# Forward pass of a transformer mixing several attention and convolution layers

A Trainium2 kernel in Tile, and a series of changes to it. Each change is traced through the code, then its result is given.

The kernel keeps the 256-token residual stream in `h` as 128 partitions by 8 column blocks, and runs memory, convolution, attention, feed-forward and gating layers over it. `fm` and `tm` stream weights from DRAM in chunks of up to 2048 columns, split each into a high and a low F32R part, and accumulate three matmul passes per k tile in two `acc` slots of PSUM. An `evac` callback then scales, normalises or activates each finished accumulator on VectorE and ScalarE, and `add_h` feeds the next layer's squares and split inputs. Tile derives all semaphores from the reads and writes of the tiles, and each tag's slots pass from one tile to the next when the earlier tile's last access is done.

## The inputs

The reference program's inputs, by name, type and shape:

~~~text
x: float32 [1, 256, 1024]
p: float32 [2, 1, 256, 256]
w_in: float32 [2, 1024, 2664]
attn_norm: float32 [2, 1024]
mla_q_norm: float32 [2, 384]
mla_w_uq: float32 [2, 384, 576]
mla_kv_norm: float32 [2, 256]
mla_w_ukv: float32 [2, 256, 768]
rel_bias: float32 [32, 5]
w_o: float32 [2, 1024, 1024]
ffn_norm: float32 [2, 1024]
w_gate: float32 [2, 1024, 2816]
w_up: float32 [2, 1024, 2816]
w_down: float32 [2, 2816, 1024]
ple_norm: float32 [2, 1024]
w_ple_gate: float32 [2, 1024, 1024]
w_ple_proj: float32 [2, 256, 1024]
final_norm: float32 [1024]
mem_2: float32 [1, 256, 1024]
mix_norm_2: float32 [2, 1024]
a_w_in_2: float32 [1, 1024, 2560]
a_conv_w_2: float32 [1, 3, 768]
b_w_in_2: float32 [1, 1024, 1060]
b_q_gain_2: float32 [1, 64]
kv_norm_2: float32 [1024]
w_kv_shared_2: float32 [1024, 768]
k_gain_2: float32 [3, 64]
cmp_pos_2: float32 [2, 32, 64]
cmp_w1_2: float32 [2, 2048, 256]
cmp_w2_2: float32 [2, 256, 64]
rel_bias_2: float32 [32, 12]
mem_norm_2: float32 [1024]
mem_w_kv_2: float32 [2, 1024, 512]
mem_q_gain_2: float32 [2, 64]
mem_k_gain_2: float32 [2, 64]
w_out_2: float32 [2, 1024, 1024]
mlp_norm_2: float32 [2, 1024]
w_up_2: float32 [2, 1024, 4096]
w_down_2: float32 [2, 4096, 1024]
~~~

## The kernel

This version passes the check below. Parts that the changes do not touch are left out, as marked.

~~~python
import math
from contextlib import ExitStack
import numpy as np
import concourse.bass as bass
import concourse.tile as tile
from concourse import mybir
from concourse._compat import with_exitstack
F32 = mybir.dt.float32
F32R = mybir.dt.float32r
AF = mybir.ActivationFunctionType
OP = mybir.AluOpType
AX = mybir.AxisListType
S = 256
EPS = 1e-6
NEG = -1e30
CHUNK = 2048
def rng(*spans):
    return np.concatenate([np.arange(a, b) for a, b in spans])
def fm_chunks(kt, mt):
    out = []
    pairs = max(1, CHUNK // (kt * 256))
    if kt * 256 <= CHUNK:
# ... lines 23 to 34 left out
def tm_chunks(kt, n):
    g = max(1, CHUNK // n)
    return [(k, min(g, kt - k)) for k in range(0, kt, g)]
def pack_fm(w, cols=None):
    if cols is not None:
        w = w[:, cols]
    kt, mt = w.shape[0] // 128, w.shape[1] // 128
    parts = []
    for m, nm, k, nk in fm_chunks(kt, mt):
        b = w[k * 128:(k + nk) * 128, m * 128:(m + nm) * 128]
        parts.append(b.reshape(nk, 128, nm * 128).transpose(1, 0, 2).reshape(-1))
    return np.concatenate(parts)
def pack_tm(w, cols=None):
    if cols is not None:
        w = w[:, cols]
    kt, n = w.shape[0] // 128, w.shape[1]
    parts = []
    for k, nk in tm_chunks(kt, n):
        b = w[k * 128:(k + nk) * 128]
        parts.append(b.reshape(nk, 128, n).transpose(1, 0, 2).reshape(-1))
    return np.concatenate(parts)
def cols_of(v, n):
    return np.ascontiguousarray(v.reshape(n, 128).T)
O_CQ, O_CKV, O_KR, O_DQ, O_DK, O_DV, O_IQ, O_IK, O_IW, O_SQ, O_SK, O_SV = (
    0, 384, 640, 672, 992, 1056, 1120, 1632, 1696, 1704, 2024, 2344)
def win_cols():
    h = lambda o, i, n=1: (o + 64 * i, o + 64 * (i + n))
    krs = ((O_KR + 16, O_KR + 32), (O_KR, O_KR + 16))
    spans = [
        h(O_IK, 0), h(O_IK, 0), h(O_IQ, 0, 8),
        (O_CQ, O_CQ + 384), (O_CKV, O_CKV + 256),
        h(O_SK, 4), (O_KR, O_KR + 32), *krs,
        h(O_SQ, 4), h(O_DQ, 4),
        h(O_SK, 0, 2), h(O_SQ, 0, 2), h(O_SK, 2, 2), h(O_SQ, 2, 2),
        h(O_DQ, 0, 4), h(O_DK, 0), h(O_DK, 0),
    ]
    return rng(*spans)
def uq_cols():
    out = []
    for h in range(6):
        o = 96 * h
        nope = [(o, o + 64)]
        rope = [(o + 64, o + 96), (o + 80, o + 96), (o + 64, o + 80)]
        out += nope + rope if h % 2 == 0 else rope + nope
    return rng(*out)
MIX_ROWS = rng((0, 384), (384, 640), (640, 704), (960, 1024), (704, 960))
def nsa_pairs(base=0):
    return rng(*[s for i in range(6) for s in ((base + 64 * i, base + 64 * i + 64),
                                              (base + 64 * (6 + i), base + 64 * (6 + i) + 64))])
def bucket(d, mx):
    f = np.maximum(d, 1).astype(np.float32)
    big = 16 + (np.log(f / np.float32(16)) / np.float32(math.log(mx / 16)) * np.float32(16)).astype(np.int32)
    return np.where(d < 16, d, np.minimum(big, 31))
class Consts:
    def __init__(self):
        self.at, self.parts, self.n = {}, [], 0
    def add(self, name, a):
        a = np.asarray(a, np.float32)
        full = np.zeros((128, a.shape[1]), np.float32)
        full[:a.shape[0]] = a
        self.at[name] = (self.n, a.shape[1])
        self.parts.append(full)
        self.n += a.shape[1]
    def array(self):
        return np.concatenate(self.parts, axis=1)
# ... lines 100 to 118 left out
def hot_tables():
    c = Consts()
    d = np.maximum(255 - np.arange(384), 0)
    c.add("hot1", bucket(d, 128)[None, :] == np.arange(32)[:, None])
    c.add("hot2", bucket(d, 1024)[None, :] == np.arange(32)[:, None])
    return c
# ... lines 125 to 141 left out
CT = const_tables()
HT = hot_tables()
NT = nsa_tables()
class Gains:
    def __init__(self):
        self.at, self.parts, self.n = {}, [], 0
    def add(self, name, a):
        self.at[name] = (self.n, a.shape[1])
        self.parts.append(a)
        self.n += a.shape[1]
# ... lines 152 to 200 left out
def host_arrays(I):
    A = {}
# ... lines 203 to 247 left out
class Net:
    def __init__(self, ctx, tc, A):
        self.tc, self.nc, self.A = tc, tc.nc, A
        self.specs = specs()
        pool = lambda name, bufs=1, **kw: ctx.enter_context(tc.tile_pool(name=name, bufs=bufs, **kw))
        P = bass.MemoryType.PSUM
        self.keep = pool("keep")
        self.wp = pool("wp", 3)
        self.xp = pool("xp")
        self.tmp = pool("tmp", 2)
        self.dram = pool("dram", space=bass.MemoryType.DRAM)
        self.pacc = pool("pacc", 2, space=P)
# ... lines 260 to 262 left out
    def consts(self):
        nc, k = self.nc, self.keep
        self.h = k.tile([128, 8, S], F32, name="h")
        nc.sync.dma_start(self.h, self.A["xt"])
        g = self.gains_at
        self.gt = k.tile([128, self.ng], F32, name="gt")
        nc.scalar.dma_start(self.gt, self.A["gains"])
        self.c = k.tile([128, CT.n], F32, name="cst")
# ... lines 271 to 274 left out
        r = k.tile([128, 4, 128], F32R, name="cr")
# ... lines 276 to 280 left out
        o = k.tile([128, 2, 128], F32, name="ones")
# ... lines 282 to 284 left out
        e = k.tile([128, 2], F32, name="eps")
# ... lines 286 to 288 left out
    def gain(self, name, j=0, n=1):
        a = self.gains_at[name][0]
        return self.gt[:, a + j:a + j + n]
    def chunk(self, spec, off, n):
        nc = self.nc
        src = self.A[spec]
        st = self.wp.tile([128, CHUNK], F32, tag="ws", name="ws", bufs=2)
        nc.sync.dma_start(st[:, :n], bass.AP(tensor=src.tensor, offset=src.offset + off, ap=[[n, 128], [1, n]]))
        H = self.wp.tile([128, CHUNK], F32R, tag="wh", name="wh")
        L = self.wp.tile([128, CHUNK], F32R, tag="wl", name="wl")
        nc.scalar.copy(H[:, :n], st[:, :n])
        nc.vector.tensor_tensor(L[:, :n], st[:, :n], H[:, :n], op=OP.subtract)
        return H, L
    def fm(self, spec, x, evac, N=S):
        nc = self.nc
        _, kt, cols = self.specs[spec]
        mt = cols // 128
        xH, xL = x
        off, acc = 0, {}
        for m0, nm, k0, nk in fm_chunks(kt, mt):
            n = nk * nm * 128
            H, L = self.chunk(spec, off, n)
            off += 128 * n
            for m in range(m0, m0 + nm, 2):
                w = min(2, m0 + nm - m)
                if k0 == 0:
                    acc[m] = self.pacc.tile([128, 2, S], F32, tag="acc", name="acc")
                for k in range(nk):
                    for j in range(w):
                        a = k * nm * 128 + (m - m0 + j) * 128
                        for p, (wt, xt) in enumerate(((H, xH), (H, xL), (L, xH))):
                            nc.tensor.matmul(acc[m][:, j, :N], wt[:, a:a + 128], xt[:, k0 + k, :N],
                                             start=(k0 + k == 0 and j == 0 and p == 0),
                                             stop=(k0 + k == kt - 1 and p == 2), skip_group_check=True)
                if k0 + nk == kt:
                    evac(m, w, acc.pop(m)[:, :w, :N])
    def tm(self, spec, x, evac):
# ... lines 326 to 329 left out
        acc = [self.pacc.tile([128, 512], F32, tag="acc", name="acc") for _ in range(2)]
        for k0, nk in tm_chunks(kt, cols):
            n = nk * cols
            H, L = self.chunk(spec, off, n)
            off += 128 * n
            for k in range(nk):
                for b in range(2):
                    for p, (wt, xt) in enumerate(((H, xH), (H, xL), (L, xH))):
                        nc.tensor.matmul(acc[b][:, :cols], xt[:, k0 + k, b * 128:(b + 1) * 128],
                                         wt[:, k * cols:(k + 1) * cols], start=(k0 + k == 0 and p == 0),
                                         stop=(k0 + k == kt - 1 and p == 2))
        for b in range(2):
            evac(b, acc[b][:, :cols])
    def xpair(self, kt, tag="x", pool=None):
        pool = pool or self.xp
        return (pool.tile([128, kt, S], F32R, tag=tag + "H", name=tag + "H"),
                pool.tile([128, kt, S], F32R, tag=tag + "L", name=tag + "L"))
    def split(self, x, sl, src, gain=None):
        nc = self.nc
        H, L = x[0][:, sl], x[1][:, sl]
        if gain is None:
            nc.scalar.copy(H, src)
            nc.vector.tensor_tensor(L, src, H, op=OP.subtract)
        else:
            nc.scalar.activation(H, src, AF.Copy, scale=gain)
            nc.vector.scalar_tensor_tensor(L, src, gain, H, op0=OP.mult, op1=OP.subtract)
    def rsqrt(self, out, src, scale, eps=None):
        nc = self.nc
        nc.scalar.activation(out, src, AF.Ln, bias=(eps if eps is not None else self.eps)[:src.shape[0]], scale=scale)
        nc.scalar.activation(out, out, AF.Exp, scale=-0.5)
    def bank(self, pool=None, tag="s"):
        pool = pool or self.ps
        return pool.tile([128, 512], F32, tag=tag, name="bk")
    def squares(self, src, acc, first):
        nc = self.nc
        if first:
            nc.gpsimd.tensor_tensor(acc, src, src, op=OP.mult)
        else:
            q = self.tmp.tile([128, 2, S], F32, tag="sq", name="sq", bufs=1)
            nc.gpsimd.tensor_tensor(q, src, src, op=OP.mult)
            nc.gpsimd.tensor_tensor(acc, acc, q, op=OP.add)
    def rstd_of(self, acc, n, name, tokens=False):
        nc = self.nc
        bk = self.bank()
        for j in range(2):
            nc.tensor.matmul(bk[:, :S], self.ones, acc[:, j], start=(j == 0), stop=(j == 1))
        rs = self.keep.tile([128, S], F32, tag="rs", name=name, bufs=2)
        self.rsqrt(rs, bk[:, :S], 1.0 / n)
        if not tokens:
            return rs
        bt = self.bank()
        for b in range(2):
            for j in range(2):
                nc.tensor.matmul(bt[:, 2 * b:2 * b + 2], acc[:, j, b * 128:(b + 1) * 128], self.ones[:, :2],
                                 start=(j == 0), stop=(j == 1))
        rt = self.keep.tile([128, 4], F32, tag="rt", name=name + "t", bufs=2)
        self.rsqrt(rt, bt[:, :4], 1.0 / n)
        return rs, rt
    def start_norm(self, *gains):
        self.nacc = self.tmp.tile([128, 2, S], F32, tag="nacc", name="nacc", bufs=1)
        self.nx = [(self.xpair(8, t), g) for g, t in gains]
        return [x for x, _ in self.nx]
    def norm_pair(self, j):
        for x, g in self.nx:
            for k in (2 * j, 2 * j + 1):
                self.split(x, k, self.h[:, k], self.gain(g, k))
        self.squares(self.h[:, 2 * j:2 * j + 2], self.nacc, j == 0)
    def add_h(self, m, w, ps):
        nc = self.nc
        assert w == 2
        nc.vector.tensor_tensor(self.h[:, m:m + 2], self.h[:, m:m + 2], ps, op=OP.add)
        self.norm_pair(m // 2)
    def bc(self, rs, n):
        return rs[:, None, :].to_broadcast([128, n, S])
    def head_norm(self, out, src, gain, eighth=False):
        nc = self.nc
        n, N = src.shape[1], src.shape[2]
        q = self.tmp.tile([128, 2, S], F32, tag="hn", name="hn")[:, :n, :N]
        nc.scalar.activation(q, src, AF.Square)
        bk = self.bank().rearrange("p (a s) -> p a s", a=2)[:, :n, :N]
        for j in range(n):
# ... lines 411 to 416 left out
    def row_heads(self, pool, heads, score, values, out, scale=1.0, causal=True, gates=None, first=True, last=True):
        nc = self.nc
        wid = (128, 256) if causal else (256, 256)
        W = S + wid[0]
        off = (S, 0)
        q0 = (0, S - wid[0])
        for h in heads:
            mx = pool.tile([128, 2], F32, tag="mx", name="mx", bufs=4)
            sm = pool.tile([128, 2], F32, tag="sm", name="sm", bufs=4)
            bk = self.bank()
            pw = pool.tile([128, W], F32, tag="pw", name="pw", bufs=4)
            pT = pool.tile([128, W], F32, tag="pT", name="pT", bufs=4)
            for qb in (1, 0):
                score(h, qb, bk[:, off[qb]:off[qb] + wid[qb]])
            if causal:
                for qb in (1, 0):
                    nc.vector.tensor_reduce(mx[:, qb:qb + 1], bk[:, off[qb]:off[qb] + wid[qb]], axis=AX.X, op=OP.max,
                                            negate=True)
            else:
                nc.vector.tensor_reduce(mx[:, ::-1], bk.rearrange("p (a s) -> p a s", a=2), axis=AX.X, op=OP.max,
                                        negate=True)
            if scale != 1.0:
                nc.vector.tensor_scalar(mx, mx, scale, None, op0=OP.mult)
            for qb in (1, 0):
                nc.scalar.activation(pw[:, off[qb]:off[qb] + wid[qb]], bk[:, off[qb]:off[qb] + wid[qb]], AF.Exp,
                                     bias=mx[:, qb:qb + 1], scale=scale, accum_out=sm[:, qb:qb + 1])
            nc.vector.reciprocal(sm, sm)
            for qb in (1, 0):
                r = pw[:, off[qb]:off[qb] + wid[qb]]
                if gates is not None:
                    nc.vector.tensor_scalar(r, r, sm[:, qb:qb + 1], gates(h, qb), op0=OP.mult, op1=OP.mult)
                else:
                    nc.vector.tensor_scalar(r, r, sm[:, qb:qb + 1], None, op0=OP.mult)
            bt = self.bank(self.pt, "t")
            for kb in (0, 1):
                for qb in range(2):
                    if wid[qb] > 128 * kb:
                        a = S * kb + qb * 128 - q0[kb]
                        nc.tensor.transpose(bt[:, a:a + 128], pw[:, off[qb] + kb * 128:off[qb] + kb * 128 + 128],
                                            self.ident)
            self.flip = not self.flip
            (nc.scalar.copy if self.flip else nc.vector.tensor_copy)(pT, bt[:, :W])
            for kb in (0, 1):
                nc.tensor.matmul(out(h)[:, q0[kb]:], values(h, kb), pT[:, S * kb:S * kb + S - q0[kb]],
                                 start=(first and kb == 0), stop=(last and kb == 1), skip_group_check=True)
    flip = False
    def bias_tiles(self, pool, hot, rel, nh):
        nc = self.nc
        rt = pool.tile([32, nh], F32, name="rel")
        nc.scalar.dma_start(rt, self.A[rel])
        bk = self.bank()
        nc.tensor.matmul(bk[:nh, :384], rt, hot, start=True, stop=True)
        vec = pool.tile([16, 384], F32, name="vec")
        nc.vector.tensor_copy(vec[:nh], bk[:nh, :384])
        d = self.dram.tile([nh, 384], F32, name="toep" + rel)
        nc.scalar.dma_start(d, vec[:nh])
        return d
    def load_bias(self, pool, tag, d, nh):
        nc = self.nc
        bH = pool.tile([128, nh, S], F32R, tag=tag + "H", name="bH")
        bL = pool.tile([128, nh, S], F32R, tag=tag + "L", name="bL")
        for a in range(0, nh, 2):
            n = min(2, nh - a)
            st = self.tmp.tile([128, 2, S], F32, tag="gu", name="bst", bufs=3)
            nc.scalar.dma_start(st[:, :n], bass.AP(tensor=d.tensor, offset=d.offset + a * 384,
                                                   ap=[[1, 128], [384, n], [1, S]]))
            nc.scalar.copy(bH[:, a:a + n], st[:, :n])
            nc.vector.tensor_tensor(bL[:, a:a + n], st[:, :n], bH[:, a:a + n], op=OP.subtract)
        return bH, bL
    def add_bits(self, out, bits, stop=True):
        self.nc.tensor.matmul(out, self.negI, bits, start=False, stop=stop, skip_group_check=True)
    def attention1(self, i, x):
        nc, acc = self.nc, self.nacc
        with ExitStack() as ctx:
            pool = ctx.enter_context(self.tc.tile_pool(name=f"at{i}", bufs=1))
            mix = self.xpair(8, "m", pool)
            rs, rt = self.rstd_of(acc, 1024, "rs", tokens=True)
            tile_ = lambda n, name, dt=F32: pool.tile([128, n, S], dt, name=name)
            ikq = tile_(5, "ikq")
            cqr, ckr = self.xpair(3, "cq", pool), self.xpair(2, "ck", pool)
            csq = pool.tile([128, 5, S], F32, tag="q6", name="csq")
            yx = tile_(2, "yx")
            sk, sq, dq, dk = tile_(2, "sk"), tile_(2, "sq"), tile_(2, "dq"), tile_(1, "dk")
            rs2 = pool.tile([128, S], F32, name="rs2")
            nc.gpsimd.tensor_tensor(rs2, rs, rs, op=OP.mult)
            def scaled(out, ps, f=None):
                if f is None:
                    nc.vector.tensor_tensor(out, ps, self.bc(rs, ps.shape[1]), op=OP.mult)
                else:
                    nc.vector.scalar_tensor_tensor(out, ps, f, self.bc(rs, ps.shape[1]), op0=OP.mult, op1=OP.mult)
            def lora(j, ps):
                x_, k, name = (cqr, j, "cq") if j < 3 else (ckr, j - 3, "ckv")
                self.split(x_, k, ps, self.gain(f"{name}{i}", k))
                nc.scalar.activation(csq[:, j], ps, AF.Square)
            def evac_in(m, w, ps):
                if m < 4:
# ... lines 513 to 532 left out
            vt = pool.tile([128, 2, 384], F32, name="vt")
            iw = pool.tile([128, 2, 8], F32, name="iw")
            def evac_tm(b, ps):
                nc.vector.tensor_scalar(iw[:, b], ps[:, :8], rt[:, 2 * b:2 * b + 1], 0.125 * 8 ** -0.5,
                                        op0=OP.mult, op1=OP.mult)
                nc.scalar.activation(vt[:, b], ps[:, 8:], AF.Copy, scale=rt[:, 2 * b:2 * b + 1])
            self.fm(f"win{i}", x, evac_in)
            self.tm(f"wtm{i}", x, evac_tm)
# ... lines 541 to 548 left out
            def score(h, qb, out):
                n = 128 * (qb + 1)
                r = 64 if h == 4 else 64 * (h % 2)
                nc.tensor.matmul(out, dqh(h)[:, qb * 128:qb * 128 + 128], dk[r:r + 64, 0, :n], start=True, stop=False,
                                 skip_group_check=True)
                for b in (bH, bL):
                    nc.tensor.matmul(out, self.revR, b[:, h, 256 - n:], start=False, stop=False,
                                     skip_group_check=True)
                self.add_bits(out, drop[:, qb, :n])
            for hs, slot in (((0, 1), 3), ((2, 3), 4), ((4,), 5)):
                o = self.po.tile([128, S], F32, tag="o", name="o")
# ... lines 560 to 567 left out
    def after_lora(self, i, pool, rs, rs2, rt, csq, cqr, ckr, ikq):
# ... lines 569 to 573 left out
        r = pool.tile([128, 2, S], F32, name="rlr")
# ... lines 575 to 578 left out
        self.tabq = pool.tile([128, 2, S], F32, name="tabq")
# ... lines 580 to 587 left out
        t = pool.tile([128, 4], F32, name="rkt")
# ... lines 589 to 593 left out
    def top_keys(self, pool, ikq, iw):
        nc = self.nc
        isc = pool.tile([128, 2, S], F32, name="isc")
        drop = pool.tile([128, 2, S], F32R, name="drop")
        full = pool.tile([128, S], F32, name="cfull")
        nc.gpsimd.memset(full[:, :128], 0.0)
        nc.gpsimd.tensor_copy(full[:, 128:], self.cc("cbits"))
        for qb in (1, 0):
            n = 128 * (qb + 1)
            for g in ((0, 2), (1, 3), (4, 6), (5, 7)):
# ... lines 604 to 608 left out
                rl = self.tmp.tile([128, 2, S], F32, tag="gu", name="rl", bufs=3)[:, :, :n]
# ... lines 610 to 618 left out
            for r in range(8):
                m8 = pool.tile([128, 8], F32, tag="m8", name="m8", bufs=2)
                nc.vector.max(out=m8, in_=v)
                nc.vector.match_replace(out=v, in_to_replace=m8, in_values=v, imm_value=-3e38)
            nc.vector.scalar_tensor_tensor(drop[:, qb, :n], v, -2e38, full[:, 256 - n:], op0=OP.is_gt, op1=OP.max)
        return drop
    def low_rank(self, i, pool, mix, cqr, ckr, yx):
        nc = self.nc
        q6 = pool.tile([128, 6, S], F32, tag="q6", name="q6")
        k6 = pool.tile([128, 6, S], F32, name="k6")
        v6 = pool.tile([128, 2, 384], F32, name="v6")
        kt = pool.tile([128, S], F32, name="krt")
# ... lines 631 to 637 left out
        def evac_q(m, w, ps):
            nc.vector.tensor_tensor(q6[:, m:m + w], ps, self.tabq, op=OP.mult)
        def evac_k(m, w, ps):
            for a in range(2):
                r = 64 * a
                o = k6[r:r + 64, 2 * m + a:2 * (m + w):2]
                nc.vector.tensor_tensor(o, ps[r:r + 64], self.rkv[r:r + 64, None, :].to_broadcast([64, w, S]),
                                        op=OP.mult)
        def evac_v(b, ps):
            nc.scalar.activation(v6[:, b], ps, AF.Copy, scale=self.rkvt[:, 2 * b:2 * b + 1])
        self.fm(f"uq{i}", cqr, evac_q)
        self.fm(f"uk{i}", ckr, evac_k)
        self.tm(f"uv{i}", ckr, evac_v)
        def score(h, qb, out):
            nc.tensor.matmul(out, q6[:, h, qb * 128:qb * 128 + 128], k6[:, h, :128 * (qb + 1)], start=True,
                             stop=False, skip_group_check=True)
            self.add_bits(out[:, 128 * qb:], self.cbits)
        for p in range(3):
            o = self.po.tile([128, S], F32, tag="o", name="o")
            self.row_heads(pool, (2 * p, 2 * p + 1), score, lambda h, kb: v6[:, kb, 64 * h:64 * h + 64],
                           lambda h: o[64 * (h % 2):64 * (h % 2) + 64], scale=96 ** -0.5)
            nc.scalar.copy(mix[0][:, p], o)
            nc.vector.tensor_tensor(mix[1][:, p], o, mix[0][:, p], op=OP.subtract)
    def stick(self, pool, hs, kk, qq, values, mix, slot, base):
        nc = self.nc
        n = len(hs)
        q0 = (0, 128)
        W = S + 128
        wts = []
        for h in hs:
            z = self.bank()[:, :W]
            sp = pool.tile([128, W], F32, tag="pw", name="sp", bufs=4)
            wt = pool.tile([128, W], F32, tag="pT", name="wt", bufs=4)
            for kb in range(2):
                nc.tensor.matmul(z[:, S * kb:S * kb + S - q0[kb]], kk(h)[:, kb * 128:(kb + 1) * 128],
                                 qq(h)[:, q0[kb]:], start=(kb == 0), stop=False, skip_group_check=True)
                self.add_bits(z[:, S * kb:S * kb + 128], self.sbits)
            nc.scalar.activation(sp, z, AF.Abs)
            nc.scalar.activation(sp, sp, AF.Exp, scale=-1.0)
            nc.scalar.activation(sp, sp, AF.Ln, bias=1.0)
            nc.vector.scalar_tensor_tensor(sp, z, 0.0, sp, op0=OP.max, op1=OP.add)
            nc.tensor.matmul(z[:, 128:S], self.nones, sp[:, S:], start=False, stop=False, skip_group_check=True)
            nc.tensor.matmul(z, self.ntri, sp, start=False, stop=True, skip_group_check=True)
            nc.scalar.activation(wt, z, AF.Exp)
            wts.append(wt)
        o = self.po.tile([128, S], F32, tag="o", name="o")
        for a, h in enumerate(hs):
            r = base + 64 * a
            for kb in range(2):
                nc.tensor.matmul(o[r:r + 64, q0[kb]:], values(h, kb), wts[a][:, S * kb:S * kb + S - q0[kb]], start=(kb == 0),
                                 stop=(kb == 1), skip_group_check=True)
        r, e = base, base + 64 * n
        nc.scalar.copy(mix[0][r:e, slot], o[r:e])
        nc.vector.tensor_tensor(mix[1][r:e, slot], o[r:e], mix[0][r:e, slot], op=OP.subtract)
    def ple_in(self, i):
        nc = self.nc
        x = self.xpair(2, "p", self.xp)
        pt = self.tmp.tile([128, 2, S], F32, tag="sq", name="pin", bufs=1)
        nc.scalar.dma_start(pt, self.A["pt"][:, i])
        self.split(x, slice(0, 2), pt)
        pp = self.keep.tile([128, 8, S], F32, tag="pp", name="pp")
        def evac(m, w, ps):
            nc.scalar.copy(pp[:, m:m + w], ps)
        self.fm(f"pp{i}", x, evac)
        return pp
    def ffn1(self, i, x):
        nc, acc = self.nc, self.nacc
        with ExitStack() as ctx:
            pool = ctx.enter_context(self.tc.tile_pool(name=f"ff{i}", bufs=1))
            f = self.xpair(22, "f", pool)
            rs = self.rstd_of(acc, 1024, "rs")
            def evac(m, w, ps):
                t = self.tmp.tile([128, 2, S], F32, tag="gu", name="gu", bufs=3)
                nc.vector.tensor_tensor(t, ps, self.bc(rs, 2), op=OP.mult)
                nc.scalar.activation(t[:, 0], t[:, 0], AF.Silu)
                nc.vector.tensor_tensor(t[:, 0], t[:, 0], t[:, 1], op=OP.mult)
                self.split(f, m // 2, t[:, 0])
            self.fm(f"gu{i}", x, evac)
            nx = self.start_norm((f"ple{i}", "x"))
            self.fm(f"dn{i}", f, self.add_h)
        return nx[0]
    def ple1(self, i, x, pp, nxt):
        nc, acc = self.nc, self.nacc
        rs = self.rstd_of(acc, 1024, "rs")
        nx = self.start_norm(*nxt)
        def evac(m, w, ps):
            t = self.tmp.tile([128, 2, S], F32, tag="gu", name="gu", bufs=3)
            nc.vector.tensor_tensor(t, ps, self.bc(rs, 2), op=OP.mult)
            nc.scalar.activation(t, t, AF.Sigmoid)
            nc.vector.tensor_tensor(t, t, pp[:, m:m + w], op=OP.mult)
            self.add_h(m, w, t)
        self.fm(f"pg{i}", x, evac)
        return nx
    def memory(self):
        nc = self.nc
        with ExitStack() as ctx:
            pool = ctx.enter_context(self.tc.tile_pool(name="mem", bufs=1))
            x = self.xpair(8, "x", pool)
            acc = pool.tile([128, 2, S], F32, name="macc")
            mm = self.keep.tile([128, 8, S], F32, tag="pp", name="mm")
            self.mk, self.mv = (mm[:, 0:2], mm[:, 4:6]), (mm[:, 2:4], mm[:, 6:8])
            for j in range(4):
                m = self.tmp.tile([128, 2, S], F32, tag="gu", name="min", bufs=3)
                nc.scalar.dma_start(m, self.A["memt"][:, 2 * j:2 * j + 2])
                for a in range(2):
                    self.split(x, 2 * j + a, m[:, a], self.gain("mem", 2 * j + a))
                self.squares(m, acc, j == 0)
            rs, rt = self.rstd_of(acc, 1024, "rm", tokens=True)
            for i in range(2):
                k, v = self.mk[i], self.mv[i]
                def evac_k(m, w, ps):
                    nc.vector.tensor_tensor(k, ps, self.bc(rs, 2), op=OP.mult)
                    self.head_norm(k, k, self.gain(f"mk{i}"))
                def evac_v(b, ps):
                    nc.scalar.activation(v[:, b], ps, AF.Copy, scale=rt[:, 2 * b:2 * b + 1])
                self.fm(f"mk{i}", x, evac_k)
                self.tm(f"mv{i}", x, evac_v)
    def mem_attention(self, i, pool, ps, rs, mix):
        nc = self.nc
        q = pool.tile([128, 2, S], F32, name="mq")
# ... lines 758 to 760 left out
        def score(h, qb, out):
            r = 64 * (h % 2)
            nc.tensor.matmul(out, q[r:r + 64, h // 2, qb * 128:(qb + 1) * 128], k[r:r + 64, h // 2], start=True,
                             stop=True)
        def go():
            for p in range(2):
                o = self.po.tile([128, S], F32, tag="o", name="o")
                self.row_heads(pool, (2 * p, 2 * p + 1), score, lambda h, kb: v[:, kb, 64 * h:64 * h + 64],
                               lambda h: o[64 * (h % 2):64 * (h % 2) + 64], causal=False)
                self.split(mix, 6 + p, o)
        return go
    def conv_layer(self, x):
        nc, acc = self.nc, self.nacc
        with ExitStack() as ctx:
            pool = ctx.enter_context(self.tc.tile_pool(name="conv", bufs=1))
            mix = self.xpair(8, "m", pool)
            rs = self.rstd_of(acc, 1024, "rs")
            y = pool.tile([128, 6, S], F32, name="y")
            def evac(m, w, ps):
                if m == 0:
                    self.mem_attention(0, pool, ps, rs, mix)()
                elif m < 14:
                    j = m // 2 - 1
                    t = self.tmp.tile([128, 2, S], F32, tag="gu", name="gu", bufs=3)
                    nc.vector.tensor_tensor(t, ps, self.bc(rs, 2), op=OP.mult)
                    v, o = t[:, 0], y[:, j]
                    nc.vector.tensor_tensor(v, v, t[:, 1], op=OP.mult)
                    nc.vector.tensor_scalar(o, v, self.gain("conv2", j), None, op0=OP.mult)
                    for d in (1, 2):
                        nc.vector.scalar_tensor_tensor(o[:, d:], v[:, :S - d], self.gain(f"conv{2 - d}", j), o[:, d:],
                                                       op0=OP.mult, op1=OP.add)
                else:
                    j = m - 14
                    t = self.tmp.tile([128, 2, S], F32, tag="gu", name="gu", bufs=3)
                    nc.vector.tensor_tensor(t, ps, self.bc(rs, 2), op=OP.mult)
                    nc.vector.tensor_tensor(t, t, y[:, j:j + 2], op=OP.mult)
                    self.split(mix, slice(j, j + 2), t)
# ... lines 798 to 801 left out
    def mlp(self, i, x, nxt):
        nc, acc = self.nc, self.nacc
        with ExitStack() as ctx:
            pool = ctx.enter_context(self.tc.tile_pool(name=f"mlp{i}", bufs=1))
            f = self.xpair(32, "f", pool)
            rs = self.rstd_of(acc, 1024, "rs")
            def evac(m, w, ps):
                t = self.tmp.tile([128, 2, S], F32, tag="gu", name="gu", bufs=3)
                nc.vector.scalar_tensor_tensor(t, ps, 0.0, self.bc(rs, 2), op0=OP.max, op1=OP.mult)
                nc.scalar.activation(t, t, AF.Square)
                self.split(f, slice(m, m + 2), t)
            self.fm(f"up{i}", x, evac)
# ... lines 814 to 817 left out
            def last(m, w, ps):
                nc.vector.tensor_tensor(self.h[:, m:m + 2], self.h[:, m:m + 2], ps, op=OP.add)
                nc.sync.dma_start(self.A["out"][:, m:m + 2], self.h[:, m:m + 2])
            self.fm(f"md{i}", f, last)
    def shared(self, keep, pool, x, rs, rt):
        nc = self.nc
        u = pool.tile([128, 4, S], F32, name="u")
        self.ksw = keep.tile([128, 2, S], F32, name="ksw")
        self.vsw = keep.tile([128, 2, S], F32, name="vsw")
        def evac(m, w, ps):
            if m < 4:
                nc.vector.tensor_tensor(u[:, m:m + w], ps, self.bc(rs, w), op=OP.mult)
            else:
                nc.vector.tensor_tensor(self.ksw, ps, self.bc(rs, w), op=OP.mult)
                for b in range(2):
                    self.head_norm(self.ksw[:, b:b + 1], self.ksw[:, b:b + 1], self.gain(f"kg{b + 1}"))
        def evac_v(b, ps):
            nc.scalar.activation(self.vsw[:, b], ps, AF.Copy, scale=rt[:, 2 * b:2 * b + 1])
        self.fm("skv", x, evac)
        self.tm("svv", x, evac_v)
        c2 = pool.tile([128, 2, 2, 64], F32, name="c2")
        nc.scalar.dma_start(c2, self.A["c2"])
        self.kcbd = keep.tile([128, 2, 16], F32, name="kcbd")
        self.vcbd = keep.tile([128, 2, 64], F32, name="vcbd")
        nc.gpsimd.memset(self.kcbd, 0.0)
        pos = self.gain("pos", 0, 32).rearrange("p (k j) -> p k j", k=2)
        for kv in range(2):
            f = pool.tile([128, 16, 32], F32, tag="fl", name="fl", bufs=2)
            nc.gpsimd.memset(f, 0.0)
            for a in range(2):
                r = slice(64 * a, 64 * a + 64)
                for e in range(2):
                    o = f[r, 8 * e:8 * e + 8].rearrange("p j (g c) -> p g j c", g=2)[:, :, :, :15]
                    src = u[r, 2 * kv:2 * kv + 2].rearrange("p g (c j a) -> p g j c a", j=8, a=2)[:, :, :, e:e + 15, a]
                    nc.vector.tensor_tensor(o, src, pos[r, kv, None, 8 * e:8 * e + 8, None]
                                            .to_broadcast([64, 2, 8, 15]), op=OP.add)
            fx = (pool.tile([128, 16, 32], F32R, tag="fH", name="fH", bufs=2),
                  pool.tile([128, 16, 32], F32R, tag="fLo", name="fL", bufs=2))
            self.split(fx, slice(0, 16), f)
            hid = pool.tile([128, 2, 32], F32, tag="hid", name="hid", bufs=2)
            def evac_h(m, w, ps):
                nc.scalar.activation(hid[:, m:m + w], ps, AF.Gelu_apprx_tanh)
            self.fm(f"c1{kv}", fx, evac_h, N=32)
            bk = self.bank()
            if kv == 0:
                for g in range(2):
                    for t in range(2):
                        nc.tensor.matmul(bk[64 * g:64 * g + 64, :16], c2[:, 0, t], hid[:, t, 16 * g:16 * g + 16],
                                         start=(t == 0), stop=(t == 1))
                kc = pool.tile([128, 1, 16], F32, name="kc")
                nc.vector.tensor_copy(kc[:, 0], bk[:, :16])
                self.head_norm(kc, kc, self.gain("kg0"))
                for g in range(2):
                    nc.vector.tensor_copy(self.kcbd[64 * g:64 * g + 64, g, :15], kc[64 * g:64 * g + 64, 0, :15])
            else:
                rep = pool.tile([128, 2, 4, 32], F32, name="hrep")
                nc.vector.tensor_copy(rep, hid[:, :, None, :].to_broadcast([128, 2, 4, 32]))
                for t in range(2):
                    nc.tensor.matmul(bk[:, :64], rep[:, t].rearrange("p a c -> p (a c)"), c2[:, 1, t], start=(t == 0),
                                     stop=(t == 1))
                for g in range(2):
                    nc.vector.tensor_scalar(self.vcbd[:, g], bk[:, :64], self.gm[:, g:g + 1], None, op0=OP.mult)
    def cn(self, n):
        return self.cnsa[:, NT.at[n][0]:NT.at[n][0] + NT.at[n][1]]
    def nsa_layer(self, x):
        nc, acc = self.nc, self.nacc
        with ExitStack() as ctx:
            pool = ctx.enter_context(self.tc.tile_pool(name="nsa", bufs=1))
            mix = self.xpair(8, "m", pool)
            rs, rt = self.rstd_of(acc, 1024, "rs", tokens=True)
            gm = pool.tile([128, 2], F32, name="gm")
            a = NT.at["gmask"][0]
            nc.scalar.dma_start(gm, self.A["cnsa"][:, a:a + 2])
            self.gm = gm
            q = pool.tile([128, 6, S], F32, name="q")
            gr = pool.tile([36, S], F32, name="gr")
            gates = pool.tile([128, 2, 36], F32, name="gates")
            mp = []
            def evac(m, w, ps):
                if m == 0:
                    self.mem_attention(1, mp[0], ps, rs, mix)()
                elif m < 8:
                    nc.vector.tensor_tensor(q[:, m - 2:m], ps, self.bc(rs, w), op=OP.mult)
                    self.head_norm(q[:, m - 2:m], q[:, m - 2:m], self.gain("bq"), eighth=True)
                else:
                    nc.vector.tensor_tensor(gr, ps[:36, 0], rs[:36], op=OP.mult)
                    bk = self.bank()
                    for b in range(2):
                        nc.tensor.transpose(bk[:, 64 * b:64 * b + 36], gr[:, b * 128:(b + 1) * 128], self.ident[:36, :36])
                    b2 = bk[:, :128].rearrange("p (b c) -> p b c", b=2)[:, :, :36]
                    nc.scalar.activation(gates, b2, AF.Exp, scale=-1.0)
                    nc.vector.tensor_scalar(gates, gates, 1.0, None, op0=OP.add)
                    nc.vector.reciprocal(gates, gates)
            with self.tc.tile_pool(name="bmem", bufs=1) as sub:
                mp.append(sub)
                self.fm("bin", x, evac)
            with self.tc.tile_pool(name="shared", bufs=1) as sub:
                xk = self.xpair(8, "y", sub)
                for k in range(8):
                    self.split(xk, k, self.h[:, k], self.gain("kv", k))
                self.shared(pool, sub, xk, rs, rt)
            with self.tc.tile_pool(name="nsab", bufs=1) as sub:
                self.nsa(sub, q, gates, mix)
            nx = self.start_norm(("mlp1", "x"))
            self.fm("out1", mix, self.add_h)
        return nx[0]
    def nsa(self, pool, q, gates, mix):
        nc = self.nc
        self.cnsa = pool.tile([128, NT.n], F32, name="cnsa")
        nc.scalar.dma_start(self.cnsa, self.A["cnsa"])
        bH, bL = self.load_bias(pool, "b", self.toep2, 12)
        gate = lambda br: gates.rearrange("p b (g i r) -> p b i g r", g=2, r=3)[:, :, :, :, br]
        tb = pool.tile([128, 12, 4], F32, name="tb")
        nc.gpsimd.memset(tb, 0.0)
        for c in range(4):
            nc.scalar.dma_start(tb[32 * c:32 * c + 32, :, c], self.A["rel2"])
        hot = self.cn("hotc").rearrange("p (c s) -> p c s", c=4)
        inv = pool.tile([128, 2, 16], F32R, name="cinv")
        nc.vector.tensor_copy(inv, self.cn("cinv").rearrange("p (b c) -> p b c", b=2))
        val = self.cn("cval").rearrange("p (b c) -> p b c", b=2)
        pc = pool.tile([128, 2, 12, 16], F32, name="pc")
        m12 = pool.tile([128, 2, 12], F32, name="m12")
        for qb in range(2):
            bk = self.bank()[:, :192].rearrange("p (h c) -> p h c", h=12)
            qs = slice(qb * 128, qb * 128 + 128)
            for c in range(4):
                nc.tensor.matmul(bk[:, :, 4 * c:4 * c + 4], hot[:, c, qs], tb, start=(c == 0), stop=False,
                                 skip_group_check=True)
            for i in range(6):
                nc.tensor.matmul(bk[:, 2 * i:2 * i + 2], q[:, i, qs], self.kcbd, start=False, stop=False,
                                 skip_group_check=True)
            self.add_bits(bk, inv[:, qb, None, :].to_broadcast([128, 12, 16]))
            p, m = pc[:, qb], m12[:, qb]
            ex = lambda a: a[:, :, None].to_broadcast([128, 12, 16])
            nc.vector.tensor_reduce(m, bk, axis=AX.X, op=OP.max)
            nc.vector.tensor_tensor(p, bk, ex(m), op=OP.subtract)
            nc.scalar.activation(p, p, AF.Exp)
            nc.vector.tensor_reduce(m, p, axis=AX.X, op=OP.add)
            nc.vector.reciprocal(m, m)
            m2 = m.rearrange("p (i g) -> p i g", g=2)
            nc.vector.tensor_tensor(m2, m2, gate(0)[:, qb], op=OP.mult)
            nc.vector.tensor_tensor(p, p, ex(m), op=OP.mult)
            nc.vector.tensor_tensor(p, p, val[:, qb, None, :].to_broadcast([128, 12, 16]), op=OP.mult)
        pcT = pool.tile([128, 2, S], F32, name="pcT")
# ... lines 962 to 968 left out
        for i in range(6):
            o = self.po.tile([128, S], F32, tag="o", name="o")
            r = 32 * (i % 4)
            nc.tensor.matmul(o, vb[r:r + 32], pcT[r:r + 32, i // 4], start=True, stop=False, skip_group_check=True)
            for b in range(2):
                def score(g, qb, out):
                    n, rr = 128 * (qb + 1), slice(64 * g, 64 * g + 64)
                    nc.tensor.matmul(out, q[rr, i, qb * 128:qb * 128 + 128], self.ksw[rr, b, :n], start=True,
                                     stop=False, skip_group_check=True)
                    for bt in (bH, bL):
                        nc.tensor.matmul(out, self.revR, bt[:, 2 * i + g, 256 - n:], start=False, stop=False,
                                         skip_group_check=True)
                    self.add_bits(out[:, 128 * qb:], self.cbits)
                self.row_heads(pool, (0, 1), score,
                               lambda g, kb: self.vsw[:, kb, 128 * b + 64 * g:128 * b + 64 * g + 64],
                               lambda g: o[64 * g:64 * g + 64],
                               gates=lambda g, qb: gate(b + 1)[:, qb, i, g:g + 1], first=False, last=(b == 1))
            self.split(mix, i, o)
    def run(self):
        self.consts()
        with ExitStack() as ctx:
            pool = ctx.enter_context(self.tc.tile_pool(name="pre", bufs=2))
            hot = pool.tile([32, HT.n], F32, name="hot")
# ... lines 992 to 1018 left out
def net_kernel(ctx: ExitStack, tc: tile.TileContext, A, gains):
    net = Net(ctx, tc, A)
    net.gains_at, net.ng = gains.at, gains.n
    net.run()
def kernel(**inputs):
    import concourse.bacc as bacc
    from concourse.bass_utils import run_bass_kernel_spmd
    I = {k: np.asarray(v) for k, v in inputs.items()}
    arrays = host_arrays(I)
    nc = bacc.Bacc("TRN2", target_bir_lowering=False, num_devices=1)
    A = {k: nc.dram_tensor(f"in_{k}", v.shape, mybir.dt.from_np(v.dtype), kind="ExternalInput").ap()
         for k, v in arrays.items()}
    A["out"] = nc.dram_tensor("out", (128, 8, S), F32, kind="ExternalOutput").ap()
# ... lines 1032 to 1037 left out
~~~

## The check

Each version is built for the chip and then run in the instruction-level simulator with its race detector on. The run must end, and the outputs must be finite and agree with the reference within bounds. A version can fail by a data race (a PSUM bank conflict among them), a semaphore race, a deadlock, NaN or inf, wrong values, a read of memory that it has not written, or a refusal by the build. The simulator fills memory that was never written with NaN and refuses most reads of bytes that still belong to an earlier tile. Tile gives a tile its slot at its first write; tiles of one tag take their slots in the order in which the code first writes them, while other ready work may be reordered; a deadlock over slots is found when the kernel is built.

## Change 1, to the kernel above

~~~diff
--- before.py
+++ after.py
@@ -353,8 +353,11 @@
         else:
             nc.scalar.activation(H, src, AF.Copy, scale=gain)
             nc.vector.scalar_tensor_tensor(L, src, gain, H, op0=OP.mult, op1=OP.subtract)
+    def log_exp(self):
+        self.tc.keep_in_program_order(self.nc.scalar.preload_act_table_set("natural_log_exp_and_others"))
     def rsqrt(self, out, src, scale, eps=None):
         nc = self.nc
+        self.log_exp()
         nc.scalar.activation(out, src, AF.Ln, bias=(eps if eps is not None else self.eps)[:src.shape[0]], scale=scale)
         nc.scalar.activation(out, out, AF.Exp, scale=-0.5)
     def bank(self, pool=None, tag="s"):
@@ -672,6 +675,7 @@
                 nc.tensor.matmul(z[:, S * kb:S * kb + S - q0[kb]], kk(h)[:, kb * 128:(kb + 1) * 128],
                                  qq(h)[:, q0[kb]:], start=(kb == 0), stop=False, skip_group_check=True)
                 self.add_bits(z[:, S * kb:S * kb + 128], self.sbits)
+            self.log_exp()
             nc.scalar.activation(sp, z, AF.Abs)
             nc.scalar.activation(sp, sp, AF.Exp, scale=-1.0)
             nc.scalar.activation(sp, sp, AF.Ln, bias=1.0)
~~~

The change adds `log_exp`, which preloads the table set `natural_log_exp_and_others` and is kept in program order, and calls it in every `rsqrt` and for every head in `stick`. Two things are to be checked: whether the order that `keep_in_program_order` fixes can be met together with the slot waits of the tiles around each preload, and whether every activation of another set still finds its own table loaded.

`preload_act_table_set` names no tile. In `rstd_of` it falls behind the matmuls into `bk` and ahead of the `Ln` that first writes `rs`. `rs` has two slots, and in the printed lines a layer hands its `rs` only to calls made within that same function, so every reader there of an older `rs` is earlier in the code. In `stick`, `r = base + 64 * a` and `o[r:r + 64]` must fit 128 partitions, so a call has at most two heads. At most two `wt` tiles of the four `pT` slots live across a preload, while `z` and `sp` end inside their iteration. A preload that falls inside an `evac` of `fm` stands behind that accumulator's matmuls, and the chunk tiles written after it wait on earlier chunks. These slot waits point to earlier lines, the direction of the fixed order, so they close no circle.

`Silu`, `Sigmoid` and `Gelu_apprx_tanh` may need other sets. The Trainium skill's page "ScalarE: Activation LUTs" says that the back end puts a load before every activation that needs one, and that the named set holds both exp and ln. A preload may therefore move a switch or add one; each function still reads its own table.

Verdict: it passes the check.

Result: the version passed the check.

## Change 2, to the kernel above

~~~diff
--- before.py
+++ after.py
@@ -353,8 +353,16 @@
         else:
             nc.scalar.activation(H, src, AF.Copy, scale=gain)
             nc.vector.scalar_tensor_tensor(L, src, gain, H, op0=OP.mult, op1=OP.subtract)
+    def log_exp(self):
+        if not self.have_log_exp:
+            self.tc.keep_in_program_order(self.nc.scalar.preload_act_table_set("natural_log_exp_and_others"))
+        self.have_log_exp = True
+    have_log_exp = False
+    def other_table(self):
+        self.have_log_exp = False
     def rsqrt(self, out, src, scale, eps=None):
         nc = self.nc
+        self.log_exp()
         nc.scalar.activation(out, src, AF.Ln, bias=(eps if eps is not None else self.eps)[:src.shape[0]], scale=scale)
         nc.scalar.activation(out, out, AF.Exp, scale=-0.5)
     def bank(self, pool=None, tag="s"):
~~~

The change adds a preload of `natural_log_exp_and_others` to `rsqrt`, emitted only while `have_log_exp` is false, and an `other_table` method that nothing calls. Two things are to be checked: whether each `Ln` and `Exp` after a `Silu`, `Sigmoid` or `Gelu_apprx_tanh` still runs with its table loaded, and whether the one ordered preload fits with the instructions and slot waits around it.

`have_log_exp` starts as the class value `False` and becomes `True` in the first `log_exp`. No line calls `other_table`, so the program holds exactly one preload. Later a `Silu` in `ffn1` or a `Sigmoid` in `ple1` may make another set active, and the following `Ln` in `rsqrt` has no explicit preload in front of it. It needs none for its values: the back end places a table load before every activation whose set is not active. The flag is Python state and steers only the extra instruction.

The printed layers, and `memory`, each call `rstd_of` before anything that normalises heads. There the preload stands between the matmuls into `bk` and the `Ln` that first writes `rs`. With no `rs` before it, this tile takes one of two free slots and waits for no release. The preload itself reads and writes no tile and takes no bytes of a pool. `bk` is filled by lines ahead of it and read by a line behind it, so the order and the data dependence run the same way.

Verdict: it passes the check.

Result: the version passed the check.

## Change 3, on top of change 2

~~~diff
--- before.py
+++ after.py
@@ -680,6 +680,7 @@
                 nc.tensor.matmul(z[:, S * kb:S * kb + S - q0[kb]], kk(h)[:, kb * 128:(kb + 1) * 128],
                                  qq(h)[:, q0[kb]:], start=(kb == 0), stop=False, skip_group_check=True)
                 self.add_bits(z[:, S * kb:S * kb + 128], self.sbits)
+            self.log_exp()
             nc.scalar.activation(sp, z, AF.Abs)
             nc.scalar.activation(sp, sp, AF.Exp, scale=-1.0)
             nc.scalar.activation(sp, sp, AF.Ln, bias=1.0)
@@ -714,6 +715,7 @@
             pool = ctx.enter_context(self.tc.tile_pool(name=f"ff{i}", bufs=1))
             f = self.xpair(22, "f", pool)
             rs = self.rstd_of(acc, 1024, "rs")
+            self.other_table()
             def evac(m, w, ps):
                 t = self.tmp.tile([128, 2, S], F32, tag="gu", name="gu", bufs=3)
                 nc.vector.tensor_tensor(t, ps, self.bc(rs, 2), op=OP.mult)
@@ -728,6 +730,7 @@
         nc, acc = self.nc, self.nacc
         rs = self.rstd_of(acc, 1024, "rs")
         nx = self.start_norm(*nxt)
+        self.other_table()
         def evac(m, w, ps):
             t = self.tmp.tile([128, 2, S], F32, tag="gu", name="gu", bufs=3)
             nc.vector.tensor_tensor(t, ps, self.bc(rs, 2), op=OP.mult)
@@ -864,7 +867,15 @@
             self.split(fx, slice(0, 16), f)
             hid = pool.tile([128, 2, 32], F32, tag="hid", name="hid", bufs=2)
             def evac_h(m, w, ps):
-                nc.scalar.activation(hid[:, m:m + w], ps, AF.Gelu_apprx_tanh)
+                t = self.tmp.tile([128, 2, 32], F32, tag="hn", name="ge")
+                nc.scalar.activation(t, ps, AF.Square)
+                nc.vector.tensor_scalar(t, t, 0.044715, 1.0, op0=OP.mult, op1=OP.add)
+                nc.vector.tensor_tensor(t, t, ps, op=OP.mult)
+                nc.vector.tensor_scalar(t, t, -50.0, None, op0=OP.max)
+                nc.scalar.activation(t, t, AF.Exp, scale=-2 * math.sqrt(2 / math.pi))
+                nc.vector.tensor_scalar(t, t, 1.0, None, op0=OP.add)
+                nc.vector.reciprocal(t, t)
+                nc.vector.tensor_tensor(hid[:, m:m + w], t, ps, op=OP.mult)
             self.fm(f"c1{kv}", fx, evac_h, N=32)
             bk = self.bank()
             if kv == 0:
@@ -913,7 +924,8 @@
                     for b in range(2):
                         nc.tensor.transpose(bk[:, 64 * b:64 * b + 36], gr[:, b * 128:(b + 1) * 128], self.ident[:36, :36])
                     b2 = bk[:, :128].rearrange("p (b c) -> p b c", b=2)[:, :, :36]
-                    nc.scalar.activation(gates, b2, AF.Exp, scale=-1.0)
+                    nc.vector.tensor_scalar(gates, b2, -80.0, None, op0=OP.max)
+                    nc.scalar.activation(gates, gates, AF.Exp, scale=-1.0)
                     nc.vector.tensor_scalar(gates, gates, 1.0, None, op0=OP.add)
                     nc.vector.reciprocal(gates, gates)
             with self.tc.tile_pool(name="bmem", bufs=1) as sub:
~~~

The change calls `log_exp` in `stick` and `other_table` in `ffn1` and `ple1`, computes the GELU of `evac_h` from `Square`, `Exp` and vector operations, and clamps the input of `gates`. Two things are to be checked: whether the preloads that `have_log_exp` now lets through can keep program order without a cycle through tile slots, and whether the new chain on `t` matches the tanh GELU within bounds.

`ffn1` and `ple1` clear the flag only after their own `rstd_of`, and neither `evac` there calls `rsqrt`. After a `Silu` the next preload is thus in `ple1`'s `rstd_of`; after a `Sigmoid` it is at the next `log_exp` behind `ple1`. The matmuls of `gu`, `dn` or `pg` and the first writes of that layer's `nx` precede, in the code, the preload that follows the layer, whatever tag `nxt` carries. The `rs` written behind it takes one of two slots, and the preceding layer's evacuations are already listed. No slot wait crosses a preload backwards.

The tanh GELU equals ps · sigmoid(2·sqrt(2/π)·(ps + 0.044715·ps³)). The chain forms that cubic in `t`, then exp(−1.5958·t), adds 1, inverts and multiplies by `ps`. The floor of −50 limits the exponent to 79.8, so the `Exp` reaches 4.5e34, below 3.4e38. The floor acts only for `ps` below about −9.7, where the factor is some 2e-35. Each vector step has at most one PSUM input. `t` takes one of two `hn` slots, and the tile two places before it, of an earlier `head_norm` or `evac_h` call, is last read on an earlier line. The floor of −80 on `gates` likewise gives at most 5.5e34.

Verdict: it passes the check.

Result: the version passed the check.

## Change 4, on top of change 3

~~~diff
--- before.py
+++ after.py
@@ -924,8 +924,7 @@
                     for b in range(2):
                         nc.tensor.transpose(bk[:, 64 * b:64 * b + 36], gr[:, b * 128:(b + 1) * 128], self.ident[:36, :36])
                     b2 = bk[:, :128].rearrange("p (b c) -> p b c", b=2)[:, :, :36]
-                    nc.vector.tensor_scalar(gates, b2, -80.0, None, op0=OP.max)
-                    nc.scalar.activation(gates, gates, AF.Exp, scale=-1.0)
+                    nc.scalar.activation(gates, b2, AF.Exp, scale=-1.0)
                     nc.vector.tensor_scalar(gates, gates, 1.0, None, op0=OP.add)
                     nc.vector.reciprocal(gates, gates)
             with self.tc.tile_pool(name="bmem", bufs=1) as sub:
~~~

The change removes the clamp at -80 before the `Exp` of `gates`, so that the activation reads `b2` from PSUM and writes `gates` itself. Two things are to be checked: whether the order and slot waits around the remaining `log_exp` preloads can all be met, and whether `gates` is finite and correct after the reciprocal for every value that `b2` can hold.

The diff touches no `log_exp` and no `other_table` call. `nsa_layer` opens with `rstd_of`, which sets the flag, and nothing inside the layer clears it. No preload therefore falls between that `rstd_of` and the end of `shared` and `nsa`, the span in which `gates` is written and read. In `ple1` and after it, a preload follows the last listed matmul of the layer whose table it replaces, so the tiles first written ahead of it wait only on earlier lines. Here the `Exp` takes over as reader of `b2`, and the bank is released after it.

`gates` is 1 / (1 + exp(−b2)). Large positive `b2` gives 1, and inf needs `b2` below about −88.7, where exp passes 3.4e38. The kernel at the top, which keeps the finiteness rule, applies this very `Exp` to `b2`. `b2` is the transpose of `gr`, made from the `"bin"` accumulator and `rs`, and the rewritten GELU of `evac_h` comes only afterwards in `shared`. So `b2` holds the same numbers, and they need no floor.

Verdict: it passes the check.

Result: the version passed the check.

## Change 5, on top of change 3

~~~diff
--- before.py
+++ after.py
@@ -715,7 +715,6 @@
             pool = ctx.enter_context(self.tc.tile_pool(name=f"ff{i}", bufs=1))
             f = self.xpair(22, "f", pool)
             rs = self.rstd_of(acc, 1024, "rs")
-            self.other_table()
             def evac(m, w, ps):
                 t = self.tmp.tile([128, 2, S], F32, tag="gu", name="gu", bufs=3)
                 nc.vector.tensor_tensor(t, ps, self.bc(rs, 2), op=OP.mult)
~~~

The change removes the `other_table` call from `ffn1`, so that `have_log_exp` is no longer cleared before the `Silu` activations there. Two things are to be checked: whether the `Ln` and `Exp` of the `rstd_of` in `ple1` have their table loaded after those activations, and whether the preloads still emitted after `ple1` can keep program order with the slot waits around them.

`ffn1` opens with `rstd_of`, which leaves the flag `True`, and nothing there clears it any more. The `rstd_of` in `ple1` therefore emits no preload ahead of its `Ln`. "ScalarE: Activation LUTs" in the Trainium skill says that a back-end pass puts a table load before every activation that needs one. Such a load stands before each of the `Ln` and the `Exp` that needs one, so their values are right; the flag only governs the extra instruction.

`ple1` still clears the flag after its own `rstd_of`, and its `evac` calls neither `rsqrt` nor `log_exp`. The next preload is thus emitted behind the whole `fm(f"pg{i}", x, evac)`. The first writes of `nx` and of the new `nacc`, and the last matmuls that read `x`, all stand ahead of it, so a slot wait between them lies wholly on one side. In a following `rstd_of`, `bk` is written ahead of the preload and `rs`, with two slots, behind it. The preload holds no tile, so its order adds no backward wait.

Verdict: it passes the check.

Result: the version passed the check.
